# Start-up of the encoder step: an early ScalarE activation in the constant setup, and the engine that splits the first layer's V weights

A Trainium2 kernel in Tile, reviewed for correctness before it was run.

## The reference

~~~python
import jax, jax.numpy as jnp
from jax import lax
import numpy as np
D_MODEL = 1024
BATCH = 1
SEQ = 512
DEPTH = 4
DEC_BATCH = 1
DEC_SEQ = 64
PAST_LEN = 256
CHUNK = 64
N_MIXERS = 3
N_A = (DEPTH + 2) // 3
N_B = (DEPTH + 1) // 3
N_C = DEPTH // 3
NORM_EPS = 1e-6
NEG_INF = -1e30
A_HEADS = 8
A_HEAD_DIM = D_MODEL // A_HEADS
A_WIDTH = A_HEADS * A_HEAD_DIM
A_BAND_CHUNKS = 9
A_REACH = (A_BAND_CHUNKS - 1) * CHUNK
A_REL_CLIP = 128
B_HEADS = 16
B_KV_HEADS = 4
B_HEAD_DIM = D_MODEL // B_HEADS
B_GROUP = B_HEADS // B_KV_HEADS
B_WIDTH = B_HEADS * B_HEAD_DIM
B_KV_WIDTH = B_KV_HEADS * B_HEAD_DIM
B_WINDOW = 128
B_BAND_CHUNKS = B_WINDOW // CHUNK + 1
B_REACH = B_WINDOW
C_HEADS = 16
C_NOPE = 64
C_ROPE = 32
C_QK = C_NOPE + C_ROPE
C_V = 64
C_Q_LORA = 512
C_KV_LORA = 256
C_WIDTH = C_HEADS * C_V
C_QBLOCK = 128
ROPE_THETA = 10000.0
kernel_name = 'hybrid_stream_encoder_step'
def rmsnorm(x, g):
    xf = x.astype(jnp.float32)
    y = xf * lax.rsqrt(jnp.mean(xf * xf, axis=-1, keepdims=True) + NORM_EPS)
    return (y * g.astype(jnp.float32)).astype(x.dtype)
def rope(x, pos):
    half = x.shape[-1] // 2
    inv = ROPE_THETA ** (-jnp.arange(half, dtype=jnp.float32) / half)
    ang = pos.astype(jnp.float32)[:, None] * inv[None, :]
    shape = (1, x.shape[1]) + (1,) * (x.ndim - 3) + (half,)
    cos = jnp.cos(ang).reshape(shape).astype(x.dtype)
    sin = jnp.sin(ang).reshape(shape).astype(x.dtype)
    x1, x2 = x[..., :half], x[..., half:]
    return jnp.concatenate([x1 * cos - x2 * sin, x1 * sin + x2 * cos], axis=-1)
def alibi_slopes(n):
    return 2.0 ** (-8.0 * jnp.arange(1, n + 1, dtype=jnp.float32) / n)
def attend(q, k, v, scale, bias=None, mask=None, sinks=None):
    s = jnp.einsum('bqhgd,bkhd->bhgqk', q, k).astype(jnp.float32) * scale
    if bias is not None:
        s = s + bias
    if mask is not None:
        s = jnp.where(mask, s, NEG_INF)
    if sinks is None:
        p = jax.nn.softmax(s, axis=-1)
    else:
        sk = sinks.astype(jnp.float32)[None, :, :, None, None]
        m = jnp.maximum(jnp.max(s, axis=-1, keepdims=True), sk)
        e = jnp.exp(s - m)
        p = e / (jnp.sum(e, axis=-1, keepdims=True) + jnp.exp(sk - m))
    return jnp.einsum('bhgqk,bkhe->bqhge', p.astype(v.dtype), v)
def band_attend_prompt(q, k, v, n_band, bias_fn, scale, sinks=None):
    n, s = q.shape[0], q.shape[1]
    pad = (n_band - 1) * CHUNK
    span = n_band * CHUNK
    kp = jnp.pad(k, ((0, 0), (pad, 0), (0, 0), (0, 0)))
    vp = jnp.pad(v, ((0, 0), (pad, 0), (0, 0), (0, 0)))
    kpos = jnp.arange(span)
    bias = bias_fn((pad + jnp.arange(CHUNK))[:, None] - kpos[None, :])
    def one_chunk(c):
        start = c * CHUNK
        qb = lax.dynamic_slice_in_dim(q, start, CHUNK, axis=1)
        kb = lax.dynamic_slice_in_dim(kp, start, span, axis=1)
        vb = lax.dynamic_slice_in_dim(vp, start, span, axis=1)
        valid = (start - pad + kpos) >= 0
        return attend(qb, kb, vb, scale, bias, valid[None, :], sinks)
    out = lax.map(one_chunk, jnp.arange(s // CHUNK))
    return jnp.moveaxis(out, 0, 1).reshape((n, s) + out.shape[3:])
def band_attend_sample(q, k_cache, v_cache, k_new, v_new, bias_fn, scale, sinks=None):
    k = jnp.concatenate([k_cache, k_new], axis=1)
    v = jnp.concatenate([v_cache, v_new], axis=1)
    l, t = k_cache.shape[1], q.shape[1]
    d = (l + jnp.arange(t))[:, None] - jnp.arange(l + t)[None, :]
    return attend(q, k, v, scale, bias_fn(d), None, sinks), k, v
def chunk_causal_attend_prompt(q, k, v, scale):
    n, s = q.shape[0], q.shape[1]
    kchunk = jnp.arange(s) // CHUNK
    def one_block(i):
        start = i * C_QBLOCK
        qb = lax.dynamic_slice_in_dim(q, start, C_QBLOCK, axis=1)
        qchunk = (start + jnp.arange(C_QBLOCK)) // CHUNK
        mask = kchunk[None, :] <= qchunk[:, None]
        return attend(qb, k, v, scale, None, mask)
    out = lax.map(one_block, jnp.arange(s // C_QBLOCK))
    return jnp.moveaxis(out, 0, 1).reshape((n, s) + out.shape[3:])
def gated_out(o, g, w_out):
    return (o.reshape(g.shape) * jax.nn.silu(g)) @ w_out
def mixer_a(xp, xs, ck, cv, norm_g, w_in, q_g, k_g, rel, w_out):
    scale = A_HEAD_DIM ** -0.5
    def bias_fn(d):
        idx = jnp.clip(d, -A_REL_CLIP, A_REL_CLIP) + A_REL_CLIP
        return rel.astype(jnp.float32)[:, idx][:, None]
    def proj(x):
        n, s = x.shape[0], x.shape[1]
        z = rmsnorm(x, norm_g) @ w_in
        q, k, v, g = jnp.split(z, 4, axis=-1)
        q = rmsnorm(q.reshape(n, s, A_HEADS, 1, A_HEAD_DIM), q_g)
        k = rmsnorm(k.reshape(n, s, A_HEADS, A_HEAD_DIM), k_g)
        v = v.reshape(n, s, A_HEADS, A_HEAD_DIM)
        return q, k, v, g
    qp, kp, vp, gp = proj(xp)
    op = band_attend_prompt(qp, kp, vp, A_BAND_CHUNKS, bias_fn, scale)
    qs, ks, vs, gs = proj(xs)
    os_, kall, vall = band_attend_sample(qs, ck, cv, ks, vs, bias_fn, scale)
    return (gated_out(op, gp, w_out), gated_out(os_, gs, w_out),
            kp[:, -A_REACH:], vp[:, -A_REACH:], kall[:, -A_REACH:], vall[:, -A_REACH:])
def mixer_b(xp, xs, ck, cv, norm_g, w_in, q_g, k_g, sinks, w_out):
    scale = B_HEAD_DIM ** -0.5
    slopes = alibi_slopes(B_HEADS)[:, None, None]
    snk = sinks.reshape(B_KV_HEADS, B_GROUP)
    def bias_fn(d):
        return (-slopes * jnp.abs(d).astype(jnp.float32)).reshape(B_KV_HEADS, B_GROUP, d.shape[0], d.shape[1])
    def proj(x):
        n, s = x.shape[0], x.shape[1]
        z = rmsnorm(x, norm_g) @ w_in
        o1 = B_WIDTH
        o2 = o1 + B_KV_WIDTH
        o3 = o2 + B_KV_WIDTH
        q = rmsnorm(z[..., :o1].reshape(n, s, B_KV_HEADS, B_GROUP, B_HEAD_DIM), q_g)
        k = rmsnorm(z[..., o1:o2].reshape(n, s, B_KV_HEADS, B_HEAD_DIM), k_g)
        v = z[..., o2:o3].reshape(n, s, B_KV_HEADS, B_HEAD_DIM)
        return q, k, v, z[..., o3:]
    qp, kp, vp, gp = proj(xp)
    op = band_attend_prompt(qp, kp, vp, B_BAND_CHUNKS, bias_fn, scale, snk)
    qs, ks, vs, gs = proj(xs)
    os_, kall, vall = band_attend_sample(qs, ck, cv, ks, vs, bias_fn, scale, snk)
    return (gated_out(op, gp, w_out), gated_out(os_, gs, w_out),
            kp[:, -B_REACH:], vp[:, -B_REACH:], kall[:, -B_REACH:], vall[:, -B_REACH:])
def mixer_c(xp, xs, ckv_cache, ckr_cache, norm_g, w_in, qa_g, w_qb, kva_g, w_kvb, q_g, k_g, w_out):
    scale = C_QK ** -0.5
    def proj(x, pos):
        n, s = x.shape[0], x.shape[1]
        z = rmsnorm(x, norm_g) @ w_in
        o1 = C_Q_LORA
        o2 = o1 + C_KV_LORA
        o3 = o2 + C_ROPE
        q = (rmsnorm(z[..., :o1], qa_g) @ w_qb).reshape(n, s, C_HEADS, 1, C_QK)
        q = jnp.concatenate([rmsnorm(q[..., :C_NOPE], q_g[:C_NOPE]),
                             rope(rmsnorm(q[..., C_NOPE:], q_g[C_NOPE:]), pos)], axis=-1)
        ckv = rmsnorm(z[..., o1:o2], kva_g)
        kr = rope(rmsnorm(z[..., o2:o3], k_g[C_NOPE:]), pos)
        return q, ckv, kr, z[..., o3:]
    def expand(ckv, kr):
        n, s = ckv.shape[0], ckv.shape[1]
        kv = (ckv @ w_kvb).reshape(n, s, C_HEADS, C_NOPE + C_V)
        k = jnp.concatenate([rmsnorm(kv[..., :C_NOPE], k_g[:C_NOPE]),
                             jnp.broadcast_to(kr[:, :, None, :], (n, s, C_HEADS, C_ROPE))], axis=-1)
        return k, kv[..., C_NOPE:]
    qp, ckv_p, kr_p, gp = proj(xp, jnp.arange(xp.shape[1]))
    kp, vp = expand(ckv_p, kr_p)
    op = chunk_causal_attend_prompt(qp, kp, vp, scale)
    past = ckv_cache.shape[1]
    qs, ckv_s, kr_s, gs = proj(xs, past + jnp.arange(xs.shape[1]))
    ks, vs = expand(jnp.concatenate([ckv_cache, ckv_s], axis=1), jnp.concatenate([ckr_cache, kr_s], axis=1))
    os_ = attend(qs, ks, vs, scale)
    return (gated_out(op, gp, w_out), gated_out(os_, gs, w_out), ckv_p, kr_p, ckv_s, kr_s)
def setup_inputs(seed: int = 0) -> dict:
    key = jax.random.key(seed)
    keys = iter(jax.random.split(key, 40))
    def nrm(shape, scale=1.0):
        return jax.random.normal(next(keys), shape, jnp.float32) * scale
    def gain(shape):
        return 1.0 + 0.02 * nrm(shape)
    la = min(A_REACH, PAST_LEN)
    lb = min(B_REACH, PAST_LEN)
    return {
        'x_prompt': nrm((BATCH, SEQ, D_MODEL)),
        'x_sample': nrm((DEC_BATCH, DEC_SEQ, D_MODEL)),
        'cache_a_k': nrm((N_A, DEC_BATCH, la, A_HEADS, A_HEAD_DIM)),
        'cache_a_v': nrm((N_A, DEC_BATCH, la, A_HEADS, A_HEAD_DIM)),
        'cache_b_k': nrm((N_B, DEC_BATCH, lb, B_KV_HEADS, B_HEAD_DIM)),
        'cache_b_v': nrm((N_B, DEC_BATCH, lb, B_KV_HEADS, B_HEAD_DIM)),
        'cache_c_kv': nrm((N_C, DEC_BATCH, PAST_LEN, C_KV_LORA)),
        'cache_c_kr': nrm((N_C, DEC_BATCH, PAST_LEN, C_ROPE)),
        'a_norm': gain((N_A, D_MODEL)),
        'a_w_in': nrm((N_A, D_MODEL, 4 * A_WIDTH), D_MODEL ** -0.5),
        'a_q_norm': gain((N_A, A_HEAD_DIM)),
        'a_k_norm': gain((N_A, A_HEAD_DIM)),
        'a_rel_bias': nrm((N_A, A_HEADS, 2 * A_REL_CLIP + 1), 0.5),
        'a_w_out': nrm((N_A, A_WIDTH, D_MODEL), A_WIDTH ** -0.5),
        'b_norm': gain((N_B, D_MODEL)),
        'b_w_in': nrm((N_B, D_MODEL, 2 * B_WIDTH + 2 * B_KV_WIDTH), D_MODEL ** -0.5),
        'b_q_norm': gain((N_B, B_HEAD_DIM)),
        'b_k_norm': gain((N_B, B_HEAD_DIM)),
        'b_sinks': nrm((N_B, B_HEADS), 0.5),
        'b_w_out': nrm((N_B, B_WIDTH, D_MODEL), B_WIDTH ** -0.5),
        'c_norm': gain((N_C, D_MODEL)),
        'c_w_in': nrm((N_C, D_MODEL, C_Q_LORA + C_KV_LORA + C_ROPE + C_WIDTH), D_MODEL ** -0.5),
        'c_q_a_norm': gain((N_C, C_Q_LORA)),
        'c_w_qb': nrm((N_C, C_Q_LORA, C_HEADS * C_QK), C_Q_LORA ** -0.5),
        'c_kv_a_norm': gain((N_C, C_KV_LORA)),
        'c_w_kvb': nrm((N_C, C_KV_LORA, C_HEADS * (C_NOPE + C_V)), C_KV_LORA ** -0.5),
        'c_q_norm': gain((N_C, C_QK)),
        'c_k_norm': gain((N_C, C_QK)),
        'c_w_out': nrm((N_C, C_WIDTH, D_MODEL), C_WIDTH ** -0.5),
    }
def reference(x_prompt, x_sample, cache_a_k, cache_a_v, cache_b_k, cache_b_v, cache_c_kv, cache_c_kr,
              a_norm, a_w_in, a_q_norm, a_k_norm, a_rel_bias, a_w_out,
              b_norm, b_w_in, b_q_norm, b_k_norm, b_sinks, b_w_out,
              c_norm, c_w_in, c_q_a_norm, c_w_qb, c_kv_a_norm, c_w_kvb, c_q_norm, c_k_norm, c_w_out):
    xp, xs = x_prompt, x_sample
    ak_p, av_p, ak_s, av_s = [], [], [], []
    bk_p, bv_p, bk_s, bv_s = [], [], [], []
    ckv_p, ckr_p, ckv_s, ckr_s = [], [], [], []
    for i in range(DEPTH):
        j = i // N_MIXERS
        kind = i % N_MIXERS
        if kind == 0:
            dp, ds, s0, s1, s2, s3 = mixer_a(xp, xs, cache_a_k[j], cache_a_v[j], a_norm[j], a_w_in[j],
                                             a_q_norm[j], a_k_norm[j], a_rel_bias[j], a_w_out[j])
            ak_p.append(s0); av_p.append(s1); ak_s.append(s2); av_s.append(s3)
        elif kind == 1:
            dp, ds, s0, s1, s2, s3 = mixer_b(xp, xs, cache_b_k[j], cache_b_v[j], b_norm[j], b_w_in[j],
                                             b_q_norm[j], b_k_norm[j], b_sinks[j], b_w_out[j])
            bk_p.append(s0); bv_p.append(s1); bk_s.append(s2); bv_s.append(s3)
        else:
            dp, ds, s0, s1, s2, s3 = mixer_c(xp, xs, cache_c_kv[j], cache_c_kr[j], c_norm[j], c_w_in[j],
                                             c_q_a_norm[j], c_w_qb[j], c_kv_a_norm[j], c_w_kvb[j],
                                             c_q_norm[j], c_k_norm[j], c_w_out[j])
            ckv_p.append(s0); ckr_p.append(s1); ckv_s.append(s2); ckr_s.append(s3)
        xp = xp + dp
        xs = xs + ds
    return (xp, xs,
            jnp.stack(ak_p), jnp.stack(av_p), jnp.stack(bk_p), jnp.stack(bv_p), jnp.stack(ckv_p), jnp.stack(ckr_p),
            jnp.stack(ak_s), jnp.stack(av_s), jnp.stack(bk_s), jnp.stack(bv_s), jnp.stack(ckv_s), jnp.stack(ckr_s))
_drawn_inputs = setup_inputs
def setup_inputs(seed=0):
    import zlib
    import numpy as np
    out = dict(_drawn_inputs(seed))
    spreads = {}
    factors = {'a_norm': 2.827,
     'a_q_norm': 8.0,
     'a_k_norm': 2.818,
     'b_norm': 2.863,
     'b_q_norm': 8.0,
     'b_k_norm': 2.855,
     'b_sinks': 5.653,
     'c_norm': 2.827,
     'c_q_a_norm': 8.0,
     'c_kv_a_norm': 2.675,
     'c_q_norm': 8.0,
     'c_k_norm': 2.723}
    for name, (base, spread) in spreads.items():
        noise = np.random.default_rng([zlib.crc32(name.encode()), seed]).standard_normal(out[name].shape)
        drawn = base * np.exp(spread * noise) if base else spread * noise
        out[name] = __import__('jax').numpy.asarray(drawn.astype(out[name].dtype))
    for name, factor in factors.items():
        out[name] = (out[name] * factor).astype(out[name].dtype)
    return out
~~~

## The kernel before

This version passed the check below.

Parts that the change does not touch are left out, as marked.

~~~python
from contextlib import ExitStack
import numpy as np
import concourse.bass as bass
import concourse.tile as tile
from concourse import mybir
from concourse._compat import with_exitstack
F32 = mybir.dt.float32
F32R = mybir.dt.float32r
BF16 = mybir.dt.bfloat16
I32 = mybir.dt.int32
AF = mybir.ActivationFunctionType
ALU = mybir.AluOpType
AX = mybir.AxisListType.X
PSUM = bass.MemoryType.PSUM
D = 1024
KD = 8
SEQ = 512
DEC = 64
TOK = SEQ + DEC
PAST = 256
EPS = 1e-6
NEG = -1e30
WS = 4
QB = 4
QSB = 3
GP = {0: [2], 1: [3], 2: [4], 4: [5], 7: [6]}
POST = (6, 7)
CT = (7,)
WB = 8
BQ = 2
TT = [(0, 128), (128, 128), (256, 128), (384, 128), (512, 64)]
HALF = TOK // 2
WT = 2 * TOK + DEC
@with_exitstack
def encoder_step(ctx: ExitStack, tc: tile.TileContext, I, O):
    nc = tc.nc
    V, S, G, PE = nc.vector, nc.scalar, nc.gpsimd, nc.tensor
    ld = nc.sync.dma_start
    const = ctx.enter_context(tc.tile_pool(name="const", bufs=1))
    big = ctx.enter_context(tc.tile_pool(name="big", bufs=1))
    ogp = ctx.enter_context(tc.tile_pool(name="ogp", bufs=1))
    wp = ctx.enter_context(tc.tile_pool(name="wp", bufs=WB))
    work = ctx.enter_context(tc.tile_pool(name="work", bufs=2))
    tiny = ctx.enter_context(tc.tile_pool(name="tiny", bufs=6))
    ps = ctx.enter_context(tc.tile_pool(name="ps", bufs=2, space=PSUM))
    def sb(n, tag, bufs=None, dt=F32, pool=work):
        return pool.tile([128, n], dt, tag=tag, name=tag, bufs=bufs)
    def ps_mm():
        return ps.tile([128, 512], F32, tag="mm", name="mm", bufs=3)
    def ps_any(i):
        return ps_mm() if i % 5 < 3 else ps_s()
    def ps_s():
        return ps.tile([128, 512], F32, tag="s", name="s", bufs=2)
    def ps_t():
        return ps.tile([128, 512], F32, tag="t", name="t", bufs=2)
    def ps_o():
        return ps.tile([128, 512], F32, tag="o", name="o", bufs=1)
    def v3(ap, n):
        return ap.rearrange("p (a b) -> p a b", b=n)
    def v4(ap, m, n):
        return ap.rearrange("p (a b c) -> p a b c", b=m, c=n)
    def bc(ap, *shape):
        return ap.to_broadcast(list(shape))
    ident = sb(128, "ident", pool=const)
    flip = sb(128, "flip", pool=const)
    flip2 = sb(128, "flip2", pool=const)
    par = sb(32, "par", pool=const)
    der = sb(32, "der", pool=const)
    mhalf = sb(1, "mhalf", pool=const)
    V.memset(mhalf, -0.5)
    half = [sb(512, f"half{i}", pool=const) for i in range(2)]
    exz = sb(512, "exz", pool=const)
    for z in half:
        G.memset(z[DEC:], 0.0)
    G.memset(exz, 0.0)
    turn = [0]
    def rows_of(tn):
        if tn == 128:
            return sb(512, "qs", QSB)
        turn[0] ^= 1
        return half[turn[0]]
    ones = sb(128, "ones", pool=const)
    V.memset(ones, 1.0)
    rb = sb(TOK, "rb", pool=const)
    rr = sb(5, "rr", pool=const)
    ep = sb(5, "ep", pool=const)
    late = [None]
    weng = [V]
    def load_x(pool, src):
        xs = []
        for k in range(KD):
            xk = sb(TOK, f"x{k}", pool=pool)
            late[0] = ld(xk, src[128 * k : 128 * k + 128, :]).ins
            xs.append(xk)
        return xs
    def rstd(ss, tn, n, inv, t=None):
        r = sb(n, "nv", pool=tiny)[:tn]
        e = EPS if t is None else ep[:tn, t : t + 1]
        for lo, hi, f in inv if isinstance(inv, list) else [(0, n, inv)]:
            V.tensor_scalar(out=r[:, lo:hi], in0=ss[:, lo:hi], scalar1=f, scalar2=e, op0=ALU.mult, op1=ALU.add)
        G.tensor_tensor(out=r, in0=r, in1=bc(mhalf[:tn], tn, n), op=ALU.pow)
        return r
    def split(h, l, src, eng=None):
        S.activation(h, src, AF.Copy)
        (eng or G).tensor_tensor(out=l, in0=src, in1=h.bitcast(F32), op=ALU.subtract)
    def load_w(srcs, n, inner=None):
        w = sb(512, "ws", WS, pool=wp)
        c = 0
        for s in srcs:
            if inner:
                ld(v3(w[:, :n], inner), s)
            else:
                m = s.shape[-1]
                ld(w[:, c : c + m], s)
                c += m
        h = sb(512, "wh", dt=F32R, pool=wp)
        l = sb(512, "wl", dt=F32R, pool=wp)
        split(h[:, :n], l[:, :n], w[:, :n], weng[0])
        return h, l
    def load_chunk(w, cols, kn=KD):
        n = sum(c[1] for c in cols)
        return [load_w([w[128 * k : 128 * k + 128, c0 : c0 + cn] for c0, cn in cols], n) for k in range(kn)]
    def load_packed(w, c0, n):
        step = 512 // n
        pieces = []
        for k in range(0, KD, step):
            src = w[128 * k : 128 * (k + step), c0 : c0 + n].rearrange("(a p) c -> p a c", p=128)
            h, l = load_w([src], 512, n)
            pieces += [(h[:, n * i : n * i + n], l[:, n * i : n * i + n]) for i in range(step)]
        return pieces
    def lo_at(t0, nh):
        return nh if t0 == nh - DEC else nh + DEC + t0
    def mm_tok(xT, nh, t0, tn, pieces, n, p=None, c0=0, w0=0):
        p = p or ps_mm()
        last = len(pieces) - 1
        out = p[:, c0 : c0 + n]
        ws = slice(w0, w0 + n)
        for i, (h, l) in enumerate(pieces):
            if tn == 128:
                xh = xT[:, i, t0 : t0 + tn]
                xl = xT[:, i, nh + DEC + t0 : nh + DEC + t0 + tn]
                PE.matmul(out, xh, h[:, ws], start=(i == 0), stop=False)
                PE.matmul(out, xh, l[:, ws], start=False, stop=False)
                PE.matmul(out, xl, h[:, ws], start=False, stop=(i == last))
            else:
                xs = xT[:, i, nh - DEC : nh + DEC]
                PE.matmul(out, xs, h[:, ws], start=(i == 0), stop=False)
                PE.matmul(out, xs, l[:, ws], start=False, stop=(i == last))
        if tn == 128:
            return out
        lo = sb(512, "hl", 1)[:64, :n]
        S.activation(lo, out[64:128], AF.Copy)
        V.tensor_tensor(out=lo, in0=out[0:64], in1=lo, op=ALU.add)
        return lo
    def tr(out, in_, perm=None):
        PE.transpose(out, in_, perm or ident)
    def pairs_of(tn, n, w, op):
        qs = rows_of(tn) if tn == 128 else sb(512, "qs", QSB)
        pt = v3(ps_t()[:, : n * tn], tn)
        if tn == 128:
            op(v3(qs[:, : n * w], w), slice(0, n))
        else:
            for e in range(2):
                op(v3(qs[64 * e : 64 * e + 64, : n * w // 2], w), slice(e, n, 2))
        return qs, pt, 128 // tn
    def hl_evac(dst_h, dst_l, src):
        S.activation(dst_h, src, AF.Copy)
        V.tensor_tensor(out=dst_l, in0=src, in1=dst_h.bitcast(F32), op=ALU.subtract)
    def new_acc(pool):
        acc = sb(5 * 128, "acc", pool=pool)
        V.memset(acc[:, TOK:], 1.0)
        return acc
    def feed(k, xk, g, xT, pool, eng, acc):
        S.activation(xT[:, k, :TOK], xk, AF.Copy, scale=g[:, k : k + 1])
        V.scalar_tensor_tensor(out=xT[:, k, TOK + DEC :], in0=xk, scalar=g[:, k : k + 1], in1=xT[:, k, :TOK].bitcast(F32),
                               op0=ALU.mult, op1=ALU.subtract)
        S.activation(xT[:, k, TOK : TOK + DEC], xT[:, k, 2 * TOK :].bitcast(F32), AF.Copy)
        if k == 0:
            S.activation(acc[:, :TOK], xk, AF.Square, scale=1.0 / 32)
        else:
            sq = sb(TOK, "xsq", 2, pool=pool)
            S.activation(sq, xk, AF.Square, scale=1.0 / 32)
            eng.tensor_tensor(out=acc[:, :TOK], in0=acc[:, :TOK], in1=sq, op=ALU.add)
    def stats(pool, acc):
        pt = ps_t()
        for t in range(5):
            PE.matmul(pt[:, 2 * t : 2 * t + 2], acc[:, 128 * t : 128 * t + 128], ones[:, 0:2], start=True, stop=True)
        ve = sb(5, "ve", pool=tiny)
        V.tensor_scalar(out=ve, in0=v3(pt[:, :10], 2)[:, :, 0], scalar1=EPS, scalar2=None, op0=ALU.add)
        end = V.tensor_scalar(out=ep, in0=ve, scalar1=EPS, scalar2=None, op0=ALU.mult)
        G.tensor_tensor(out=rr, in0=ve, in1=bc(mhalf, 128, 5), op=ALU.pow)
        return end.ins
    def spread():
        for (a, b, ts) in ((0, SEQ, range(4)), (SEQ, TOK, (4,))):
            dg = sb(512, "ex", 4)
            for i, t in enumerate(ts):
                V.tensor_scalar(out=dg[:, 128 * i : 128 * i + 128], in0=ident, scalar1=rr[:, t : t + 1], scalar2=None, op0=ALU.mult)
            pb = ps_t()[:, : b - a]
            PE.matmul(pb, ones, dg[:, : b - a], start=True, stop=True)
            S.activation(rb[:, a:b], pb, AF.Copy)
    def og_tiles():
        pairs = [v3(sb(2 * TOK, f"o{b}", pool=ogp), TOK) for b in range(KD // 2)]
        return [p[:, m] for p in pairs for m in range(2)], pairs
    def big_xT():
        return v3(big.tile([128, KD * WT], F32R, tag="T", name="T"), WT)
    def gates(xT, w, c0, ogs, done=None):
        st = []
        def half(m, og, hf):
            if not st:
                st.append(load_packed(w, c0, 128 * len(ogs)))
            pieces = st[0]
            cs = slice(hf * HALF, hf * HALF + HALF)
            ls = slice(TOK + DEC + cs.start, TOK + DEC + cs.stop)
            p = ps_mm()[:, :HALF]
            for k, (h, l) in enumerate(pieces):
                wh = h[:, m * 128 : m * 128 + 128]
                wl = l[:, m * 128 : m * 128 + 128]
                PE.matmul(p, wh, xT[:, k, cs], start=(k == 0), stop=False)
                PE.matmul(p, wh, xT[:, k, ls], start=False, stop=False)
                PE.matmul(p, wl, xT[:, k, cs], start=False, stop=(k == KD - 1))
            zt = v3(sb(TOK, "sq", 2), HALF)
            z, th = zt[:, 0, :], zt[:, 1, :]
            V.tensor_tensor(out=z, in0=p, in1=rb[:, cs], op=ALU.mult)
            S.activation(th, z, AF.Tanh, scale=0.5)
            g = th if done else og[:, cs]
            V.scalar_tensor_tensor(out=g, in0=th, scalar=1.0, in1=z, op0=ALU.add, op1=ALU.mult)
            if done:
                G.tensor_tensor(out=og[:, cs], in0=og[:, cs], in1=g, op=ALU.mult)
            if done and hf == 1:
                done(m)
        return [lambda m=m, og=og, hf=hf: half(m, og, hf) for m, og in enumerate(ogs) for hf in range(2)]
    def run(units):
        for u in units:
            u()
    def mix(main, fill):
        n, f = len(main), 0
        for i, u in enumerate(main):
            u()
            while f < len(fill) * (i + 1) // n:
                fill[f]()
                f += 1
    def split_o(oT, b, src):
        S.activation(oT[:, b, :TOK], src, AF.Copy)
        (V if b % 2 == 0 else G).tensor_tensor(out=oT[:, b, TOK:], in0=src, in1=oT[:, b, :TOK].bitcast(F32), op=ALU.subtract)
    def out_proj(w, oT, xs, after):
        for pr in range(KD // 2):
            pieces = load_packed(w, 256 * pr, 256)
            for m in range(2):
                db = 2 * pr + m
                for hf in range(2):
                    cs = slice(hf * HALF, hf * HALF + HALF)
                    ls = slice(TOK + cs.start, TOK + cs.stop)
# ... lines 253 to 266 left out
    def layer_a(li, xT, first=None):
        w = I["a_w_in"][li]
        with tc.tile_pool(name=f"la{li}", bufs=1, reuse_waits="tile") as lp:
# ... lines 270 to 272 left out
            def v_units(pp, pieces=None):
                st = [pieces] if pieces else []
                def unit(t, t0, tn):
# ... lines 276 to 281 left out
                    p = mm_tok(xT, TOK, t0, tn, st[0], 512, ps_any(t) if pieces else None)
                    S.activation(vt[:tn, t, :], p, AF.Copy, scale=rr[:tn, t : t + 1])
                    ld(O["av"][li, t0 : t0 + tn, 512 * pp : 512 * pp + 512], vt[:tn, t, :])
                return [lambda t=t, t0=t0, tn=tn: unit(t, t0, tn) for t, (t0, tn) in enumerate(TT)]
            def qk_units(pr):
                st = []
                def unit(t, t0, tn):
# ... lines 289 to 294 left out
                    sq = sb(512, "sq", 2)[:tn]
                    S.activation(sq, p, AF.Square)
                    ss = sb(4, "nss", pool=tiny)[:tn]
                    V.tensor_reduce(out=ss, in_=v3(sq, 128), axis=AX, op=ALU.add)
# ... lines 299 to 323 left out
            R = I["a_rel"]
# ... lines 325 to 401 left out
            u[0]()
            weng[0] = V
            run(u[1:])
            spread()
# ... lines 406 to 422 left out
    def layer_b(xT):
        w = I["b_w_in"][0]
        with tc.tile_pool(name="lb", bufs=1, reuse_waits="tile") as lp:
# ... lines 426 to 445 left out
            for t, (t0, tn) in enumerate(TT):
                p = mm_tok(xT, TOK, t0, tn, pieces, 512)
                sq = sb(512, "sq", 2)[:tn, :256]
                S.activation(sq, p[:, :256], AF.Square)
                S.activation(vt[:tn, t, :], p[:, 256:], AF.Copy, scale=rr[:tn, t : t + 1])
                ss = sb(4, "nss", pool=tiny)[:tn]
                V.tensor_reduce(out=ss, in_=v3(sq, 64), axis=AX, op=ALU.add)
# ... lines 453 to 471 left out
            def q_units(g):
                w_ = []
                def unit(t, t0, tn):
# ... lines 475 to 479 left out
                    sq = sb(512, "sq", 2)[:tn, :256]
                    S.activation(sq, p, AF.Square)
                    ss = sb(4, "nss", pool=tiny)[:tn]
                    V.tensor_reduce(out=ss, in_=v3(sq, 64), axis=AX, op=ALU.add)
# ... lines 484 to 610 left out
            for g in range(4):
# ... lines 612 to 614 left out
                mix(attn_units(g), fill)
            weng[0] = V
        return ogs, lambda split: gate(3, lambda m: split(6 + m))
        return ogs, lambda split: gate(3, lambda m: split(6 + m))
    def layer_c(xT):
        w = I["c_w_in"][0]
        with tc.tile_pool(name="lc", bufs=1, reuse_waits="tile") as lp:
# ... lines 622 to 660 left out
            NK = 832
# ... lines 662 to 670 left out
            for t, (t0, tn) in enumerate(TT):
                p = mm_tok(xT, TOK, t0, tn, pieces, 512)
                ss = sb(1, "nss", pool=tiny)[:tn]
                junk = sb(512, "sq", 2)[:tn]
                S.activation(junk, p, AF.Square, accum_out=ss)
                r = rstd(ss, tn, 1, 1.0 / 512, t)
                def put(out, js):
# ... lines 678 to 684 left out
            for t, (t0, tn) in enumerate(TT):
                p = mm_tok(xT, TOK, t0, tn, pieces, 288)
                ss = sb(2, "nss", pool=tiny)[:tn]
                junk = sb(512, "sq", 2)[:tn]
                S.activation(junk[:, :256], p[:, :256], AF.Square, accum_out=ss[:, 0:1])
                S.activation(junk[:, 256:288], p[:, 256:], AF.Square, accum_out=ss[:, 1:2])
                r = rstd(ss, tn, 2, [(0, 1, 1.0 / 256), (1, 2, 1.0 / 32)], t)
                cf = rows_of(tn)[:, :256]
# ... lines 693 to 702 left out
                pt = v3(ps_t(), 128)
                for j in range(2):
                    tr(pt[:, j, :], cf[:, j * 128 : j * 128 + 128])
                tr(pt[:32, 2, :], krf)
                k0 = 128 * kt
                V.tensor_copy(kslot[0][64:96, 0, k0 : k0 + tn], pt[:32, 2, :tn])
                l0 = lo_at(k0, NK)
                S.activation(ckv[:, :, k0 : k0 + tn], pt[:, 0:2, :tn], AF.Copy)
                V.tensor_tensor(out=ckv[:, :, l0 : l0 + tn], in0=pt[:, 0:2, :tn],
                                in1=ckv[:, :, k0 : k0 + tn].bitcast(F32), op=ALU.subtract)
            cst = v3(sb(512, "sq", 2)[:, :512], 256)
            copy_caches(ld(cst, I["cache_ckvT"].rearrange("(k p) t -> p k t", p=128)))
            l0 = lo_at(SEQ, NK)
            split(ckv[:, :, 512:768], ckv[:, :, l0 : l0 + PAST], cst)
            ld(kslot[0][64:96, 0, 512:768], I["cache_ckrT"])
            for j, e in ((0, 1), (1, 0), (1, 1)):
                V.tensor_copy(kslot[j][64:96, e, :], kslot[0][64:96, 0, :])
            def q_units(g):
                st = {}
                def unit(t, t0, tn):
                    if not st:
                        st["w"] = load_chunk(I["c_w_qb"][0], [(384 * g, 384)], 4)
                        st["q"] = qs_[2 * g], qs_[2 * g + 1] = [v3(sb(2 * TOK, "q", QB, pool=lp), TOK) for _ in range(2)]
                    pieces, qT = st["w"], st["q"]
                    p = mm_tok(cq, TOK, t0, tn, pieces, 384)
                    rawf = rows_of(tn)[:, :384]
                    raw = rawf[:tn]
                    S.activation(raw, p, AF.Copy)
                    sq = sb(512, "sq", 2)[:tn, :384]
                    S.activation(sq, p, AF.Square)
                    ss = sb(8, "nss", pool=tiny)[:tn]
                    V.tensor_reduce(out=ss[:, 0:4], in_=v3(sq, 96)[:, :, :64], axis=AX, op=ALU.add)
                    V.tensor_reduce(out=ss[:, 4:8], in_=v3(sq, 96)[:, :, 64:], axis=AX, op=ALU.add)
                    r = rstd(ss, tn, 8, [(0, 4, 1.0 / 64), (4, 8, 1.0 / 32)])
                    qs = v3(raw, 96)
                    for (a, b, i) in ((0, 64, 0), (64, 96, 4)):
                        (V if a == 0 else G).tensor_tensor(out=qs[:, :, a:b], in0=qs[:, :, a:b], in1=bc(r[:, i : i + 4].unsqueeze(2), tn, 4, b - a), op=ALU.mult)
                    rope(qs[:, :, 64:], qs[:, :, 64:], tabs["c_q_norm"], t, tn, 4)
                    pt = v3(ps_t(), 128)
                    for j in range(4):
                        tr(pt[:96, j, :], v3(rawf, 96)[:, j, :])
                    for j in range(2):
                        S.activation(qT[j][:96, :, t0 : t0 + tn], pt[:96, 2 * j : 2 * j + 2, :tn], AF.Copy, scale=qgc[:96])
                return [lambda t=t, t0=t0, tn=tn: unit(t, t0, tn) for t, (t0, tn) in enumerate(TT)]
            kvw = {}
            def kv_units(pr):
                kT, vt = kslot[pr % 2], vslot[pr % 2]
                def unit(ts, tn):
                    if pr // 2 not in kvw:
                        kvw[pr // 2] = load_chunk(I["c_w_kvb"][0], [(256 * pr, 512)], 2)
                    pieces = kvw[pr // 2]
                    n = len(ts)
                    p = ps_mm()
                    for i, t in enumerate(ts):
                        r_ = mm_tok(ckv, NK, 128 * t, tn, pieces, 256, p, 256 * i, 256 * (pr % 2))
                    p = (p if n == 2 else r_)[:, : 256 * n]
                    p4 = v4(p, 2, 128)
                    rawf = rows_of(tn)[:, : 128 * n]
                    raw = rawf[:tn]
                    S.activation(v4(raw, 2, 64), p4[:, :, :, :64], AF.Copy)
                    sq = sb(512, "sq", 2)[:tn, : 128 * n]
                    S.activation(sq, raw, AF.Square)
                    S.activation(v4(vt[:tn, ts[0] : ts[0] + n, :].rearrange("p t c -> p (t c)"), 2, 64), p4[:, :, :, 64:], AF.Copy)
                    ss = sb(4, "nss", pool=tiny)[:tn, : 2 * n]
                    V.tensor_reduce(out=ss, in_=v3(sq, 64), axis=AX, op=ALU.add)
                    r = rstd(ss, tn, 2 * n, 1.0 / 64)
                    qs = raw
                    V.tensor_tensor(out=v3(qs, 64), in0=v3(qs, 64), in1=bc(r.unsqueeze(2), tn, 2 * n, 64), op=ALU.mult)
                    ptf = ps_t()
                    pt = ptf[:, : n * tn]
                    for i in range(n):
                        tr(ptf[:, 128 * i : 128 * i + 128], rawf[:, 128 * i : 128 * i + 128])
                    k0 = 128 * ts[0]
                    V.tensor_copy(kT[:64, 0, k0 : k0 + n * tn], pt[:64])
                    S.activation(kT[:64, 1, k0 : k0 + n * tn], pt[64:], AF.Copy)
                return [lambda ts=ts, tn=tn: unit(ts, tn) for ts, tn in (((0, 1), 128), ((2, 3), 128), ((4, 5), 128), ((6,), 64))]
            pall = [v3(sb(4 * SEQ, f"pa{e}", pool=lp), SEQ) for e in range(2)]
            cmask = sb(512, "cmask", pool=lp)
            G.memset(cmask, 0.0)
            G.memset(cmask[0:64, 448:512], NEG)
            def soft(s, n, mask):
                nm = sb(1, "nm", pool=tiny)
                ex = sb(512, "ex", 4)[:, :n] if mask else exz[:, :n]
                tot = sb(1, "tot", pool=tiny)
                if mask:
                    V.tensor_tensor_reduce(out=ex, in0=s, in1=cmask[:, 512 - n :], scale=-1.0, scalar=1e38,
                                           op0=ALU.add, op1=ALU.min, accum_out=nm)
                    S.activation(ex, ex, AF.Exp, bias=nm, scale=-1.0, accum_out=tot)
                else:
                    V.tensor_reduce(out=nm, in_=s, axis=AX, op=ALU.max, negate=True)
                    S.activation(ex, s, AF.Exp, bias=nm, accum_out=tot)
                ri = sb(1, "ri", pool=tiny)
                V.reciprocal(ri, tot)
                V.tensor_scalar(out=ex, in0=ex, scalar1=ri, scalar2=None, op0=ALU.mult)
                return ex
            def attn_units(blk):
                kT, vt = kslot[blk % 2], vslot[blk % 2]
                tmp, has = og[blk], blk not in POST
                def head(t, e):
                    qT = qs_[blk]
                    nk = 128 * (t + 1)
                    s = ps_s()[:, :nk]
                    PE.matmul(s, qT[:96, e, 128 * t : 128 * t + 128], kT[:96, e, :nk], start=True, stop=True)
                    ex = soft(s, nk, True)
                    pt = ps_t()[:, :nk]
                    for c in range(t + 1):
                        tr(pt[:, 128 * c : 128 * c + 128], ex[:, 128 * c : 128 * c + 128])
                    S.activation(pall[e][:, : t + 1, 128 * t : 128 * t + 128], v3(pt, 128), AF.Copy)
                    if e == 1 and t == 3:
                        po = ps_o()
                        for c in range(4):
                            for h in range(2):
                                PE.matmul(po[64 * h : 64 * h + 64, 128 * c :], vt[:, c, 64 * h : 64 * h + 64],
                                          pall[h][:, c, 128 * c :], start=(c == 0), stop=(c == 3))
                        o_evac(tmp[:, :SEQ], po, has)
                def sample():
                    qT = qs_[blk]
                    s = ps_s()[:, :320]
                    for e in range(2):
                        PE.matmul(s[64 * e : 64 * e + 64], qT[:96, e, SEQ:TOK], kT[:96, e, 512:832], start=True, stop=True)
                    soft(s, 320, False)
                    pt = v3(ps_t(), 128)
                    for c in range(3):
                        tr(pt[:, c, :], exz[:, 128 * c : 128 * c + 128])
                    pts = v3(sb(512, "pts", 2), 128)
                    S.activation(pts[:, 0:3, :], pt[:, 0:3, :], AF.Copy)
                    po = ps_o()[:, :64]
                    for c in range(3):
                        for e in range(2):
                            r = slice(64 * e, 64 * e + 64)
                            PE.matmul(po[r], vt[:, 4 + c, r], pts[:, c, r], start=(c == 0), stop=(c == 2))
                    o_evac(tmp[:, SEQ:], po, has)
                return [lambda t=t, e=e: head(t, e) for t in range(4) for e in range(2)] + [sample]
            og, _ = og_tiles()
            spread()
            qs_ = {}
            def gate(b, n=1, done=lambda m: None):
                return gates(xT, w, 800 + 128 * b, og[b : b + n], done if b in POST else None)
            mix(q_units(0) + kv_units(0), gate(0, 2))
            for p in range(8):
                fill = []
                if p < 7:
                    fill += kv_units(p + 1)
                if p < 6:
                    q = q_units(p // 2 + 1) if p % 2 == 0 else q
                    fill += q[:3] if p % 2 == 0 else q[3:]
                for b in GP.get(p, []):
                    fill += gate(b)
                mix(attn_units(p), fill)
        return og, lambda split: [u for b in CT for u in gate(b, done=lambda m: split(b))]
    layers = [("a", 0), ("b", 0), ("c", 0), ("a", 1)]
    gains = []
    for kind, li in layers:
        gains.append(sb(KD, f"g{kind}{li}", pool=const))
    def load_gain(i):
        kind, li = layers[i]
        ld(gains[i], I[f"{kind}_normT"][li])
    xT = big_xT()
    first = []
    weng[0] = G
    with tc.tile_pool(name="xp0", bufs=1) as xp:
        load_gain(0)
        for k in range(KD):
            xk = sb(TOK, f"x{k}", pool=xp)
            ld(xk, I["xT"][128 * k : 128 * k + 128, :])
            first.append(load_w([I["a_w_in"][0][128 * k : 128 * k + 128, 2048:2560]], 512))
            if k == 0:
                acc = new_acc(xp)
            feed(k, xk, gains[0], xT, xp, V, acc)
        ld(ident, I["ident"])
        end = stats(xp, acc)
        ld(flip, I["flip"])
        ld(flip2, I["flip2"])
        ld(par, I["par"])
        with tc.issue_after(end):
            for i in range(1, 4):
                load_gain(i)
            for a, b, f in ((0, 2, 128 ** -0.5), (2, 3, 64 ** -0.5), (8, 32, -1.0)):
                V.tensor_scalar(out=der[:, a:b], in0=par[:, a:b], scalar1=f, scalar2=None, op0=ALU.mult)
            V.scalar_tensor_tensor(out=der[:, 3:4], in0=par[:, 3:4], scalar=96 ** -0.5, in1=par[:, 7:8], op0=ALU.mult, op1=ALU.mult)
    dp = ctx.enter_context(tc.tile_pool(name="dp", bufs=1, space=bass.MemoryType.DRAM))
    x_src = I["xT"]
    for i, (kind, li) in enumerate(layers):
        if kind == "a":
            ogs, tail = layer_a(li, xT, first if i == 0 else None)
        elif kind == "b":
            ogs, tail = layer_b(xT)
        else:
            ogs, tail = layer_c(xT)
        x_new = dp.tile([D, TOK], F32, tag=f"xd{i}", name=f"xd{i}") if i < 3 else O["yT"]
        nxt = {}
        with tc.tile_pool(name=f"op{i}", bufs=1, reuse_waits="tile") as op:
            oT = v3(sb(KD * 2 * TOK, "oT", dt=F32R, pool=op), 2 * TOK)
            if i < 3:
                acc = new_acc(op)
            def put(b):
                split_o(oT, b, ogs[b])
            def after(db, hf):
                rows = slice(128 * db, 128 * db + 128)
                if i == 3:
                    cs = slice(hf * HALF, hf * HALF + HALF)
                    ld(x_new[rows, cs], xs[db][:, cs])
                elif hf == 1:
                    if "xT" not in nxt:
                        nxt["xT"] = big_xT()
                    feed(db, xs[db], gains[i + 1], nxt["xT"], op, G, acc)
                    ld(x_new[rows], xs[db])
            units = tail(put)
            after_gate = {"a": (6, 7), "b": (6, 7), "c": CT}[kind]
            mix([lambda b=b: put(b) for b in range(KD) if b not in after_gate], units)
            xs = load_x(op, x_src)
            out_proj(I[f"{kind}_w_out"][li], oT, xs, after)
            if i < 3:
                stats(op, acc)
        x_src = x_new
        xT = nxt.get("xT")
_OUTS = {
    "yT": (D, TOK),
    "akT": (2, 8, 128, TOK),
    "av": (2, TOK, D),
    "ak_c": (2, PAST, D),
    "av_c": (2, PAST, D),
    "bkT": (4, 64, 192),
    "bv": (192, 256),
    "bk_c": (64, 256),
    "bv_c": (64, 256),
    "ckv": (TOK, 256),
    "ckr": (TOK, 32),
}
def _constants():
    i = np.arange(128)[:, None]
    c = np.arange(256)[None, :]
    slopes = (2.0 ** (-8.0 * np.arange(1, 17) / 16)).astype(np.float32)
    dist = np.abs(i - (c - 128)).astype(np.float32)
    mask = ((i < 64) & (c >= 192)) | ((i >= 64) & (c < 64))
    bias = -slopes[:, None, None] * dist[None]
    full = np.where(mask[None], np.float32(NEG), bias).astype(np.float32)
    samp = bias[:, :64, :192].reshape(8, 128, 192)
    half = 16
    inv = (np.float32(10000.0) ** (-np.arange(half, dtype=np.float32) / np.float32(half))).astype(np.float32)
    pos = np.concatenate([np.arange(SEQ), PAST + np.arange(DEC)]).astype(np.float32)
    ang = pos[:, None] * inv[None, :]
    cos, sin = np.cos(ang).astype(np.float32), np.sin(ang).astype(np.float32)
    return {
        "ident": np.eye(128, dtype=np.float32),
        "flip": np.eye(128, dtype=np.float32)[::-1],
        "flip2": np.kron(np.eye(2), np.eye(64)[::-1]).astype(np.float32),
        "bbias": full,
        "bbias_s": np.ascontiguousarray(samp),
        "rope_cos": np.concatenate([cos, cos], 1),
        "rope_sin": np.concatenate([-sin, sin], 1),
    }
def kernel(**inputs):
    import concourse.bacc as _bacc
    from concourse.bass_utils import run_bass_kernel_spmd as _run
    a = {k: np.asarray(v) for k, v in inputs.items()}
    arrays = _constants()
    arrays["xT"] = np.concatenate([a["x_prompt"][0], a["x_sample"][0]], 0).T
    for nm in ("a", "b", "c"):
        g = a[f"{nm}_norm"]
        arrays[f"{nm}_normT"] = g.reshape(g.shape[0], KD, 128).transpose(0, 2, 1)
    for nm in ("a_w_in", "a_w_out", "b_w_in", "b_w_out",
               "c_w_in", "c_q_a_norm", "c_w_qb", "c_kv_a_norm", "c_w_kvb", "c_q_norm", "c_k_norm", "c_w_out",
               "cache_a_k", "cache_a_v", "cache_b_k", "cache_b_v"):
        arrays[nm] = a[nm]
    arrays["a_rel"] = a["a_rel_bias"][:, :, np.clip(639 - np.arange(640), 0, 256)]
    arrays["cache_akT"] = a["cache_a_k"][:, 0].transpose(0, 2, 3, 1)
    arrays["cache_bkT"] = a["cache_b_k"][0, 0].transpose(1, 2, 0)
    arrays["cache_ckrT"] = a["cache_c_kr"][0, 0].T
    arrays["cache_ckvT"] = a["cache_c_kv"][0, 0].T
    wide = lambda v: np.tile(v, 128 // v.shape[0])
    rest = lambda v: np.concatenate([v[:64], np.ones(64, np.float32)])
    cols = [a["a_q_norm"][0], a["a_q_norm"][1], wide(a["b_q_norm"][0]), rest(a["c_q_norm"][0]),
            a["a_k_norm"][0], a["a_k_norm"][1], wide(a["b_k_norm"][0]), rest(a["c_k_norm"][0])]
    sinks = a["b_sinks"][0]
    arrays["par"] = np.concatenate([np.stack(cols, 1), np.tile(sinks, (128, 1)),
                                    np.repeat(sinks.reshape(8, 2).T, 64, axis=0)], 1).astype(np.float32)
    arrays = {f"in_{k}": np.ascontiguousarray(v) for k, v in arrays.items()}
    nc = _bacc.Bacc("TRN2", target_bir_lowering=False, num_devices=1, dynamic_dma_scratch_size=1024)
    ins = {k[3:]: nc.dram_tensor(k, v.shape, mybir.dt.from_np(v.dtype), kind="ExternalInput").ap() for k, v in arrays.items()}
    outs = {k: nc.dram_tensor(f"out_{k}", s, F32, kind="ExternalOutput").ap() for k, s in _OUTS.items()}
    with tile.TileContext(nc, schedule_with_timeline_sim=True) as tc:
        encoder_step(tc, ins, outs)
    res = _run(nc, [arrays], core_ids=[0]).results[0]
    r = {k: np.asarray(res[f"out_{k}"]) for k in _OUTS}
    akT = r["akT"].transpose(0, 3, 1, 2)
    av = r["av"].reshape(2, TOK, 8, 128)
    ak_c = r["ak_c"].reshape(2, PAST, 8, 128)
    av_c = r["av_c"].reshape(2, PAST, 8, 128)
    bk = r["bkT"].transpose(2, 0, 1)
    bv = r["bv"].reshape(192, 4, 64)
    out = (
        r["yT"].T[None, :SEQ],
        r["yT"].T[None, SEQ:],
        akT[:, None, :SEQ],
        av[:, None, :SEQ],
        bk[None, None, :128],
        bv[None, None, :128],
        r["ckv"][None, None, :SEQ],
        r["ckr"][None, None, :SEQ],
        np.concatenate([ak_c, akT[:, SEQ:]], 1)[:, None],
        np.concatenate([av_c, av[:, SEQ:]], 1)[:, None],
        np.concatenate([r["bk_c"].reshape(64, 4, 64), bk[128:]], 0)[None, None],
        np.concatenate([r["bv_c"].reshape(64, 4, 64), bv[128:]], 0)[None, None],
        r["ckv"][None, None, SEQ:],
        r["ckr"][None, None, SEQ:],
    )
    return tuple(np.ascontiguousarray(o) for o in out)
~~~

## The change

The change aims to shorten the start of the kernel. A one-column Square activation is issued during constant setup so that ScalarE does its activation-table work while the first loads are still in flight; the result goes into a column of `rr` that `stats` later overwrites. In the first load loop, the low-part subtraction of the eight weight tiles alternates between VectorE and GpSimd, so that GpSimd no longer carries all of them. GpSimd is restored as the split engine after the loop, so the later code starts from the same setting as before.

~~~diff
--- before.py
+++ after.py
@@ -83,8 +83,9 @@
     V.memset(ones, 1.0)
     rb = sb(TOK, "rb", pool=const)
     rr = sb(5, "rr", pool=const)
     ep = sb(5, "ep", pool=const)
+    S.activation(rr[:, 0:1], mhalf, AF.Square)
     late = [None]
     weng = [V]
     def load_x(pool, src):
         xs = []
@@ -864,12 +865,14 @@
         load_gain(0)
         for k in range(KD):
             xk = sb(TOK, f"x{k}", pool=xp)
             ld(xk, I["xT"][128 * k : 128 * k + 128, :])
+            weng[0] = (V, G)[k % 2]
             first.append(load_w([I["a_w_in"][0][128 * k : 128 * k + 128, 2048:2560]], 512))
             if k == 0:
                 acc = new_acc(xp)
             feed(k, xk, gains[0], xT, xp, V, acc)
+        weng[0] = G
         ld(ident, I["ident"])
         end = stats(xp, acc)
         ld(flip, I["flip"])
         ld(flip2, I["flip2"])
~~~

## The check

The check is the build for the chip, then a run in the instruction-level simulator with its race detector on. The run must end, and the outputs must be finite and agree with the reference within bounds. The ways it can end:

A. it passes
B. a data race: two accesses to the same memory (SBUF, PSUM or DRAM) that nothing orders, a PSUM bank conflict among them
C. a semaphore race: a wait that different increments can meet, or an increment or clear that is not ordered with a wait and can change what the wait sees
D. deadlock or hang: instructions wait on each other for ever, whether the build finds the cycle, the simulator stops, or the run times out
E. NaN or inf turns up in an output or on the way
F. wrong values: finite, but they differ from the reference by more than the check allows
G. a read of memory that was never written or still holds another tile's data, or an access out of bounds
H. the build refuses the kernel: no space, an operand or instruction that the hardware rules do not allow, or a check of the builder such as low-precision accumulation
I. the chip stops the program with an error

## The review, before the run

**The early write to `rr`.** `S.activation(rr[:, 0:1], mhalf, AF.Square)` reads `mhalf`, which `V.memset(mhalf, -0.5)` filled earlier on all 128 partitions. Both operands are [128, 1] fp32 in SBUF, and the value is 0.25. The form `S.activation(out, in, AF.Square)` without bias or scale already occurs elsewhere, as in `S.activation(sq, p, AF.Square)`.

The next writer of `rr` is `G.tensor_tensor(out=rr, in0=ve, in1=bc(mhalf, 128, 5), op=ALU.pow)` in `stats`. It writes all five columns, and every use of `rr` as a scale follows it in code order: the `scale=rr[:tn, t : t + 1]` copies and `spread`. Tile tracks the ScalarE-then-GpSimd write-after-write and the later read-after-write, so 0.25 cannot survive into a result. `rr` has its own tag in the bufs=1 `const` pool, so an earlier first write displaces no other tile.

**Engine choice in the loop.** `load_w` passes `weng[0]` into `split` when the instruction is traced, so even k uses V and odd k uses G. There is no late binding: the subtraction is emitted before the next assignment. `weng[0] = G` after the loop restores the old state, and `layer_a` still sets `weng[0] = V` where it did before.

**Legality of V for this operation.** Inputs are `ws` (fp32) and `wh` bitcast to fp32; the output is `wl` in F32R. All are SBUF tiles starting at partition 0, so no two inputs start in different quadrants. The resets inside the layers already run this instruction on V. F32R production by V is also exercised by `feed`.

**Slots.** The loop creates 8 `ws` tiles over WS = 4 slots, and 8 `wh` and 8 `wl` tiles over WB = 8 slots. All eight h/l pairs live in `first` and fit exactly, as before. The load of `ws` k = 4 reuses the slot of an earlier tile and must wait for the ScalarE copy and the subtraction of that tile. k = 0 and 4 use V, k = 1 and 5 use G.

**Deadlock.** The V subtraction of k waits only for its own load and ScalarE copy. The other V work in `feed` waits for `xk`, the gain and ScalarE results of the same or an earlier k. Nothing V needs for k = 0 to 3 depends on loads of k ≥ 4, so no cycle forms with the sync queue. `acc` is still updated only by `V.tensor_tensor` after the first Square, in k order.

**`issue_after(end)`.** `end` is still the V instruction that writes `ep`. The edges run from later V instructions to it, so the extra V subtractions traced earlier cannot close a loop.

**PSUM.** No bank is touched by the change. The pool stays at 3 + 2 + 2 + 1 = 8 banks.

**Numerics.** The subtraction is fp32 on either engine. According to the Trainium skill's "VectorE: DVE Perf Modes" page, the vector engine computes in fp32 internally, so w − h keeps the split residual. The h/l pairs feed the same matmuls.

**Contention.** V with two SBUF inputs shares ports with a GpSimd instruction that reads SBUF. The skill's "SBUF — State Buffer" page describes this as an exclusive lock, which costs time and does not affect results.

**Uninitialised reads.** None is added. The activation reads only `mhalf`, and each split reads a tile its load filled over all 512 columns.

The place that deserves the least trust is the indirect one. The changed engine load shifts the timeline-driven schedule, which could disturb slot ordering in the parts left out. Tile derives its waits from the accesses, so this should hold. The `rr` write is second, closed by the full-width overwrite.

A 95%, B 1%, C 0.5%, D 1.5%, E 0.3%, F 0.7%, G 0.4%, H 0.5%, I 0.1%

Forecast: A.

## The result

The version passed the check. It also gave the right result on a Trainium2 chip.

## An earlier try

An earlier version of this change was refused by the build:

~~~text
ValueError: Not enough space for pool "lc" with 88.625 kb per partition, max_allocated=0 in MemoryType.SB. There was 88.4375 kb per partition left
  Pool allocated at kernel.py:623
  line 989, in kernel: encoder_step(tc, ins, outs)
~~~

From that version to this one:

~~~diff
--- before.py
+++ after.py
@@ -62,36 +62,35 @@
     def bc(ap, *shape):
         return ap.to_broadcast(list(shape))
     ident = sb(128, "ident", pool=const)
     flip = sb(128, "flip", pool=const)
     flip2 = sb(128, "flip2", pool=const)
     par = sb(32, "par", pool=const)
     der = sb(32, "der", pool=const)
     mhalf = sb(1, "mhalf", pool=const)
     V.memset(mhalf, -0.5)
-    warm = sb(1, "warm", pool=tiny)
-    S.activation(warm, mhalf, AF.Square)
     half = [sb(512, f"half{i}", pool=const) for i in range(2)]
     exz = sb(512, "exz", pool=const)
     for z in half:
         G.memset(z[DEC:], 0.0)
     G.memset(exz, 0.0)
     turn = [0]
     def rows_of(tn):
         if tn == 128:
             return sb(512, "qs", QSB)
         turn[0] ^= 1
         return half[turn[0]]
     ones = sb(128, "ones", pool=const)
     V.memset(ones, 1.0)
     rb = sb(TOK, "rb", pool=const)
     rr = sb(5, "rr", pool=const)
     ep = sb(5, "ep", pool=const)
+    S.activation(rr[:, 0:1], mhalf, AF.Square)
     late = [None]
     weng = [V]
     def load_x(pool, src):
         xs = []
         for k in range(KD):
             xk = sb(TOK, f"x{k}", pool=pool)
             late[0] = ld(xk, src[128 * k : 128 * k + 128, :]).ins
             xs.append(xk)
         return xs
~~~

## Which parts matter

Each of these was run through the same check:

- the change without its part at lines 87 to 87 (from `late = [None]`) of the kernel before: passed the check
- the change without its part at lines 868 to 868 (from `first.append(load_w([I["a_w_in"][0][128 * k : 128 * k + 128, 2048:2560`) of the kernel before: passed the check
- the change without its part at lines 872 to 872 (from `ld(ident, I["ident"])`) of the kernel before: passed the check

## Why

**The write to `rr`.** `S.activation(rr[:, 0:1], mhalf, AF.Square)` reads `mhalf`, which `V.memset(mhalf, -0.5)` has filled, and leaves 0.25 in one column. In `stats`, `G.tensor_tensor(out=rr, in0=ve, in1=bc(mhalf, 128, 5), op=ALU.pow)` overwrites all five columns. The uses shown, `scale=rr[:tn, t : t + 1]` and the diagonals in `spread`, are traced after that.

Tile orders the ScalarE write before the GpSimd write because both write column 0 of `rr`. The run with the race detector on reported nothing. If the ScalarE line stood after `stats`, token block t = 0 would be scaled by 0.25 and the outputs would be finite but wrong (not run).

**Space.** This was the tight place, and the earlier try decides it. There the Square wrote a new tile, `warm = sb(1, "warm", pool=tiny)`. `tiny` is opened with `bufs=6`, and `sb` passes `bufs=None`, so that one column took six slots under a tag of its own.

The build then refused pool "lc", which asked for 88.625 kb per partition with 88.4375 kb left. The gap is 0.1875 kb, or 192 bytes. At 32 bytes for each padded slot, six slots come to exactly 192 bytes.

The two versions differ only in that tile and the place of the Square, so the tile pushed "lc" over the limit. By the same count the passing kernel has no spare bytes at that pool. One extra column in `const` would take one slot and should also fail (not run). The passing version adds no tile to the kernel before: it borrows `rr`, which already had its slot.

**The splitting engine.** `load_w` reads `weng[0]` while it traces, so each trip's subtraction is fixed before the next assignment. Trips k = 0, 2, 4, 6 use V and k = 1, 3, 5, 7 use G. Both engines subtract the same SBUF operands, and VectorE is already used for splits elsewhere. The run without the alternation passed, as G alone was in use before.

The `weng[0] = G` after the loop changes nothing while `KD` is 8, because the last trip, k = 7, has already chosen G. The run without it passed, as it must. With an odd `KD` the line would decide the engine of later splits.

**Slots and waits.** Eight `wh` and eight `wl` tiles fit the `WB` = 8 slots. The `ws` tiles have four slots, so later loads wait for the ScalarE copy and the subtraction of an earlier tile. Neither of those waits on a later load, so no cycle forms.

**Not settled.** The run without the early Square also passed, so no result depends on it. No timing is printed, so nothing shows whether the early activation or the alternation saves time.

## On a chip

This version also gave the right result on a Trainium2 chip, so for that run the question a simulator pass leaves open is answered. One hazard would be two VectorE inputs that start in different quadrants, which the Trainium skill's "VectorE: DVE Perf Modes" page says can hang together with a later VectorE instruction; in the code both inputs of the moved subtraction start at partition 0. Repeated runs and timing on the chip are not shown.

## The review in hindsight

The forecast of A was right. The deciding step was the `rr` paragraph: it found the writer that "writes all five columns" and saw that the uses come after it, so the dummy value cannot survive. The trace-time reading of `weng[0]` closed the other half.

One real gap concerns space. The review says that `rr` "displaces no other tile" but never that the change adds no tile, and it gives the SBUF budget no line of its own. The earlier try shows that 192 bytes were enough for a refusal. The size of "lc" could not be counted from the lines shown, but the absence of any new `sb(...)` call could have been stated as the reason H is unlikely.

The review also says that `weng[0] = G` "restores the old state". With `KD` = 8 the loop already ends on G, so the line does nothing. This is harmless to the forecast, but it could be counted from `(V, G)[k % 2]`.

## What to carry to other kernels

When a change needs a scratch destination, first ask whether it adds a tile. A tag of its own in a pool with several buffers, when the call passes no `bufs` of its own, costs that many padded slots, even for one column, and in a nearly full SBUF the refusal can come at some later pool. Borrowing an existing tile adds no slot, but check that the tile holds nothing still needed at that point, and find the later writer that overwrites everything borrowed before any use. When a setting is switched inside an unrolled loop, count which value the last trip leaves behind.
